# A change to a kernel

A Trainium2 kernel in Tile. Each change is traced through the code before it is run; then its result is given, and at the end why.

## The inputs

From the reference program:

~~~python
D_MODEL = 1024
BATCH = 1
SEQ = 256
DEPTH = 1
CHUNK = 64
POOL_GROUPS = 4
POOL_WINDOWS = (2, 4, 8, 16)
POOL_WIDTH = D_MODEL // 2
POOL_GROUP_DIM = POOL_WIDTH // POOL_GROUPS
SB_HEAD_DIM = 64
SB_HEADS = D_MODEL // 128
SB_WIDTH = SB_HEADS * SB_HEAD_DIM
SB_BLOCK = 128
MEM_LEN = 256
X_HEADS = 4
X_HEAD_DIM = D_MODEL // 16
X_WIDTH = X_HEADS * X_HEAD_DIM
N_BRANCHES = 3
D_FF = -(-8 * D_MODEL // (3 * 256)) * 256
RMS_EPS = 1e-6
IN_WIDTH = POOL_WIDTH + 3 * SB_WIDTH + X_WIDTH + N_BRANCHES * D_MODEL
HEAD_DIM = 64
MOBA_HEADS = 8
MOBA_BLOCK = 256
MOBA_TOPK = 3
DSA_HEADS = 8
DSA_MAX_TOPK = 256
IDX_HEADS = 8
IDX_DIM = 64
N_GROUPS = 4
EXPERTS_PER_GROUP = 8
N_EXPERTS = N_GROUPS * EXPERTS_PER_GROUP
EXPERT_TOPK = 2
EXPERT_FF = 512
DISPATCH_BLOCK = 256
Q_CHUNK = 128
ROPE_THETA = 10000.0
NEG = -1e30
MOBA_WIDTH = MOBA_HEADS * HEAD_DIM
DSA_WIDTH = DSA_HEADS * HEAD_DIM
IDX_SCALE = (IDX_HEADS * IDX_DIM) ** -0.5
IN_COLS = sum(IN_SIZES)
def setup_inputs(seed=0):
    out = dict(first_inputs(seed))
    for name, value in second_inputs(seed + 1).items():
        if name != "x":
            out[name + "_2"] = value
    return out
def setup_inputs(seed=0):
    import zlib
    import numpy as np
    out = dict(_drawn_inputs(seed))
    spreads = {}
    factors = {'pool_scale': 2.792,
     'norm_mem': 6.942,
     'norm_ffn_post': 3.063,
     'g_mix_2': 4.26,
     'g_ffn_2': 4.033,
     'b_group_2': 8.0,
     'b_expert_2': 16.01,
     'g_final_2': 8.093}
    for name, (base, spread) in spreads.items():
        noise = np.random.default_rng([zlib.crc32(name.encode()), seed]).standard_normal(out[name].shape)
        drawn = base * np.exp(spread * noise) if base else spread * noise
        out[name] = __import__('jax').numpy.asarray(drawn.astype(out[name].dtype))
    for name, factor in factors.items():
        out[name] = (out[name] * factor).astype(out[name].dtype)
    return out
~~~

## The kernel

This version passes the check below. Parts that the changes do not touch are left out, as marked.

~~~python
from contextlib import ExitStack
import numpy as np
import concourse.bass as bass
import concourse.tile as tile
from concourse import mybir
# ... lines 6 to 11 stand in the diff
AX = mybir.AxisListType
PSUM = bass.MemoryType.PSUM
P = 128
S = 256
D = 1024
NT = S // P
KT = D // P
# ... lines 19 to 23 left out
CAP = 32
NEG = -1e30
GONE = -3e38
EPS = 1e-6
# ... lines 28 to 31 left out
def DBG(name, ap):
    pass
# ... lines 34 to 43 left out
    off = 0
# ... lines 45 to 68 left out
_CONSTS = shape_constants()
@with_exitstack
def block_kernel(ctx: ExitStack, tc: tile.TileContext, A, out: bass.AP):
    nc = tc.nc
# ... lines 73 to 81 stand in the diff
        return psum.tile([P, 512], F32, name=n, tag="m", bufs=2)
# ... lines 83 to 89 stand in the diff
    ck = perm.tile([P, _CONSTS[0].shape[1]], F32, name="ck")
    half = perm.tile([P, 1], F32, name="half")
    nc.vector.memset(half, -0.5)
    nc.scalar.preload_act_table_set("natural_log_exp_and_others")
    def cst(n):
        o, w = CK_COLS[n]
        return ck[:, o:o + w]
    ident = cst("ident")
# ... lines 98 to 107 left out
    def wload(src, k, n):
        t = chunk_tile()
        v = t[:, :k * n].rearrange("p (k n) -> p k n", k=k)
        nc.sync.dma_start(out=v, in_=src)
        return v
    def rows(ap, r0, k, c0, n):
        return ap[r0:r0 + k * P, c0:c0 + n].rearrange("(k p) c -> p k c", p=P)
# ... lines 115 to 121 stand in the diff
        pool = order[homes["i"] % len(order)]
        homes["i"] += 1
        hi = pool.tile([P, a, b], F32R, name="whi", tag="whi", bufs=bufs[id(pool)])
        lo = pool.tile([P, a, b], F32R, name="wlo", tag="wlo", bufs=bufs[id(pool)])
        with ExitStack() as q:
# ... lines 127 to 130 left out
    def mm3(o, lh, rh, start, stop):
        nc.tensor.matmul(o, lhsT=lh[0], rhs=rh[0], start=start, stop=False)
        nc.tensor.matmul(o, lhsT=lh[0], rhs=rh[1], start=False, stop=False)
        nc.tensor.matmul(o, lhsT=lh[1], rhs=rh[0], start=False, stop=stop)
    def cut(act, k, tt):
        return act[0][:, k, tt * P:(tt + 1) * P], act[1][:, k, tt * P:(tt + 1) * P]
    def t_block(dst, pc, c0, k, act):
        for kt in range(k):
# ... lines 139 to 146 left out
    def ts_pieces(src, c0, n, after=(), free=0):
        kk = 2048 // n
# ... lines 149 to 156 left out
    def ts_mm(dst, pcs, act, tt):
        for k0, per, pc in pcs:
            for j in range(per):
                mm3(dst, cut(act, k0 + j, tt), (pc[0][:, j, :], pc[1][:, j, :]), k0 + j == 0, k0 + j == KT - 1)
    def ts_pair(src, c0, n, act, name, hold=1, after=(), free=0):
        o = acc_tile(name)
        kk = 2048 // n
        per = kk // 2
        group, npc, made = [], KT // per, 0
        for c in range(KT // kk):
            w = wload(rows(src, c * kk * P, kk, c0, n), kk, n)
            for h in range(2):
                group.append((c * kk + h * per, per, piece(w[:, h * per:(h + 1) * per, :], per, n,
                                                           after if made >= free else ())))
# ... lines 171 to 177 stand in the diff
    def rows_pieces(src, k0, n=2):
        w = wload(rows(src, k0 * P, n, 0, D), n, D)
        return [(k0 + j, piece(w[:, j, :].rearrange("p (h n) -> p h n", h=2), 2, 512)) for j in range(n)]
    def rows_mm(accs, pcs, get, nk, tt_major=False):
        if tt_major:
            for tt in range(NT):
# ... lines 184 to 205 stand in the diff
        nc.vector.tensor_scalar(out=m, in0=ss[:, 0:1], scalar1=ss[:, 1:2], scalar2=eps, op0=ALU.add, op1=ALU.add)
        r = small("rsr")
# ... lines 208 to 215 stand in the diff
            if hf == 0:
                nc.vector.tensor_scalar(out=n[:, cs], in0=n[:, cs], scalar1=r, scalar2=None, op0=ALU.mult)
            else:
                nc.vector.scalar_tensor_tensor(out=n[:, cs], in0=src[:, cs], scalar=r, in1=g[:, cs], op0=ALU.mult,
                                               op1=ALU.mult)
            b = m_tile("xtp")
            for j in range(4):
                kt = hf * 4 + j
                nc.tensor.transpose(b[:, j * P:(j + 1) * P], n[:, kt * P:(kt + 1) * P], ident)
            bv = b.rearrange("p (k t) -> p k t", k=4)
            ks, ts_ = slice(hf * 4, hf * 4 + 4), slice(tt * P, (tt + 1) * P)
# ... lines 227 to 238 stand in the diff
                                           op1=ALU.add)
    xst = ExitStack()
    xp = xst.enter_context(tc.tile_pool(name="xp", bufs=1, side="left"))
    def xt_tiles():
        return (xp.tile([P, KT, S], F32R, name="xhi", tag="xhi"), xp.tile([P, KT, S], F32R, name="xlo", tag="xlo"))
    def mg_tiles():
        return (dn.tile([P, KT, S], F32R, name="mgh", tag="mgh"), dn.tile([P, KT, S], F32R, name="mgl", tag="mgl"))
    w_in = A["w_in"][0]
    xt = xt_tiles()
    first = [normed_T(x[:, tt, :], g_pre, tt, *xt) for tt in range(NT)]
    s1 = ExitStack()
    mg1 = s1.enter_context(tc.tile_pool(name="mg1", bufs=1, side="left"))
    s2 = ExitStack()
    b1 = s2.enter_context(tc.tile_pool(name="b1", bufs=1, side="right"))
# ... lines 253 to 259 stand in the diff
    pscale = b1.tile([P, 4], F32, name="pscale")
    nc.sync.dma_start(out=pscale, in_=A["pool_scale"][0].rearrange("(g d) -> d g", d=P),
                        allow_slow_non_contiguous=True)
# ... lines 263 to 272 left out
    for tt in range(NT):
# ... lines 274 to 276 left out
    for g in range(4):
        bd = bands[g // 2][:, g % 2, :]
        gc = slice(g * P, (g + 1) * P)
        pm = m_tile("pm")
        nc.tensor.matmul(pm[:, 0:256], lhsT=pv[:, 0, gc], rhs=bd[:, 0:256], start=True, stop=False,
                         skip_group_check=True)
        nc.tensor.matmul(pm[:, 128:256], lhsT=pv[:, 1, gc], rhs=bd[:, 256:384], start=False, stop=True,
                         skip_group_check=True)
        mx = tmp.tile([P, S], F32, name="pmix", tag="xp")
        nc.scalar.activation(mx, pm[:, :S], AF.Copy)
        py = m_tile("py")
# ... lines 288 to 291 left out
    qT = b1.tile([P, 4, S], F32, name="qT")
    kT = b1.tile([P, 4, S], F32, name="kT")
    for dst, c0, sc in ((qT, 512, 0.125), (kT, 1024, 1.0)):
        for c in range(2):
            w = wload(rows(w_in, 0, KT, c0 + c * 256, 256), KT, 256)
            b = t_unit(w, xt, "qk")
# ... lines 298 to 304 stand in the diff
    nc.scalar.activation(xqT.rearrange("p a s -> p (a s)"), b, AF.Copy, scale=0.125)
    mt = mg_tiles()
    for tt in range(NT):
        normed_T(mem[tt], g_mem, tt, *mt)
    wkv = A["w_mem_kv"][0]
    w = wload(rows(wkv, 0, KT, 0, 256), KT, 256)
    b = t_unit(w, mt, "mk")
    mkT = b1.tile([P, 2, S], F32, name="mkT")
# ... lines 313 to 322 stand in the diff
            nc.tensor.matmul(z[:, j, 0:256], lhsT=kT[ks, hp, 0:P], rhs=qT[ks, hp, :], start=True, stop=True,
                             skip_group_check=True)
            nc.tensor.matmul(z[:, j, 256:384], lhsT=kT[ks, hp, P:S], rhs=qT[ks, hp, P:S], start=False, stop=True,
                             skip_group_check=True)
        e = tmp.tile([P, 2, 384], F32, name="se", tag="se", bufs=3)
        nc.scalar.activation(e, zv, AF.Abs)
        nc.scalar.activation(e, e, AF.Exp, scale=-1.0)
        nc.scalar.activation(e, e, AF.Ln, bias=1.0)
        nc.vector.scalar_tensor_tensor(out=e, in0=zv, scalar=0.0, in1=e, op0=ALU.max, op1=ALU.add)
        nc.vector.tensor_tensor(out=e, in0=e, in1=keep[:, None, :].to_broadcast([P, 2, 384]), op=ALU.mult)
        for j in range(2):
            nc.tensor.matmul(z[:, j, 0:256], lhsT=cst("tri"), rhs=e[:, j, 0:256], start=False, stop=True,
                             skip_group_check=True)
            nc.tensor.matmul(z[:, j, 128:256], lhsT=cst("one"), rhs=e[:, j, 256:384], start=False, stop=True,
                             skip_group_check=True)
            nc.tensor.matmul(z[:, j, 256:384], lhsT=cst("tri"), rhs=e[:, j, 256:384], start=False, stop=True,
                             skip_group_check=True)
# ... lines 340 to 343 left out
        for k, c0, c1, a0 in ((0, 0, 256, 0), (1, 128, 256, 256)):
# ... lines 345 to 351 left out
    for hp in range(2):
# ... lines 353 to 355 left out
            sc = m_tile("xs").rearrange("p (t k) -> p t k", t=2)
# ... lines 357 to 380 left out
        for kt in range(2):
# ... lines 382 to 420 left out
    for cc in range(3):
        gate1(cc)
    s2.close()
# ... lines 424 to 430 stand in the diff
    gate1(3)
    merge(branches, 1, mg1, True)
    def project(src, accs):
# ... lines 434 to 446 stand in the diff
    for tt in range(NT):
        post_norm_add(accs[tt], g_post, 4 * EPS, tt)
        first.append(normed_T(x[:, tt, :], g_pre, tt, *xt))
    DBG("x0", x)
    wfi, wfo = A["w_ffn_in"][0], A["w_ffn_out"][0]
    nf = DFF // 256
    hid = {}
    def glu(gb, ub):
        s = fp.tile([P, 512], F32, name="sl", tag="sl")
        nc.scalar.activation(s, gb, AF.Silu)
        h = fp.tile([P, 512], F32, name="hd", tag="hd")
        nc.vector.tensor_tensor(out=h, in0=ub, in1=s, op=ALU.mult)
        return h
    h0 = (fp.tile([P, 4, S], F32R, name="h0h", bufs=1), fp.tile([P, 4, S], F32R, name="h0l", bufs=1))
    gp = ts_pieces(wfi, 0, 512, first[0], 1)
# ... lines 462 to 472 stand in the diff
        ts_ = slice(tt * P, (tt + 1) * P)
        split_to(h0[0][:, :, ts_], h0[1][:, :, ts_], b.rearrange("p (k t) -> p k t", k=4))
    for j in range(4):
        hid[j] = (h0, j)
    accs = [acc_tile("fo") for _ in range(NT)]
# ... lines 478 to 483 left out
        hi = fp.tile([P, 2, S], F32R, name="hh", tag="hh", bufs=4)
# ... lines 485 to 497 left out
    g_post = gain_row(A["norm_ffn_post"][0])
    rows_mm(accs, rows_pieces(wfo, 2 * nf - 6) + rows_pieces(wfo, 2 * nf - 4) + rows_pieces(wfo, 2 * nf - 2),
            lambda kt: hid[kt], 2 * nf, tt_major=True)
# ... lines 501 to 511 stand in the diff
    first = []
    for tt in range(NT):
        post_norm_add(accs[tt], g_post, EPS, tt)
        first.append(normed_T(x[:, tt, :], g_pre, tt, *xt))
    DBG("x1", x)
    c2 = at.tile([P, _CONSTS[2].shape[1]], F32, name="c2")
    cneg = c2[:, 0:384]
    ctab = c2[:, 384:512].rearrange("p (t d) -> p t d", t=NT)
    stab = c2[:, 512:640].rearrange("p (t d) -> p t d", t=NT)
# ... lines 521 to 527 stand in the diff
                                in1=stab[:, tt, None, 0:32].to_broadcast([P, nh, 32]), op=ALU.mult)
# ... lines 529 to 542 stand in the diff
                nc.tensor.transpose(b[:, c * P:(c + 1) * P], rf[:, c * P:(c + 1) * P], ident)
# ... lines 544 to 552 stand in the diff
    pc = piece(w, KT, 72)
    kb_ = t_tile("kiwi")
    for kt in range(KT):
        mm3(kb_[:72, :S], (pc[0][:, kt, :], pc[1][:, kt, :]), (xt[0][:, kt, :], xt[1][:, kt, :]),
            kt == 0, kt == KT - 1)
    kw = tmp.tile([P, S], F32, name="kw", tag="ap", bufs=3)
    nc.scalar.activation(kw[:72, :], kb_[:72, :S], AF.Copy)
    b = m_tile("kwt")
    kwb = b[:, :144].rearrange("p (t c) -> p t c", t=NT)
    for tt in range(NT):
        nc.tensor.transpose(kwb[:, tt, :], kw[:72, tt * P:(tt + 1) * P], ident[:72, :72])
    kwt = tmp.tile([P, NT, 72], F32, name="kwtok", tag="kwtok", bufs=1)
# ... lines 565 to 571 stand in the diff
        rope_to(kr[:, 0:1, :], kwt[:, tt, None, 0:64], tt, 1)
# ... lines 573 to 581 stand in the diff
            b = m_tile("il")
            for tt, a0, a1 in SPANS:
                nc.tensor.matmul(b[:, a0:a1], lhsT=qiT[ks, h // 2, tt * P:(tt + 1) * P], rhs=kiT[ks, 0:a1 - a0],
                                 start=True, stop=True, skip_group_check=True)
            r = tmp.tile([P, 384], F32, name="irl", tag="ap", bufs=3)
# ... lines 587 to 590 left out
        for tt, a0, a1 in SPANS:
            for _ in range(TOPK // 8):
                m8 = tmp.tile([P, 8], F32, name="m8", tag="m8")
                nc.vector.max(out=m8, in_=score[:, a0:a1])
                nc.vector.match_replace(out=score[:, a0:a1], in_to_replace=m8, in_values=score[:, a0:a1],
                                        imm_value=GONE)
# ... lines 597 to 599 left out
    def attend(qT, kT, v, bias, name):
        oh = (mg2.tile([P, 4, S], F32R, name=name + "h"), mg2.tile([P, 4, S], F32R, name=name + "l"))
        for hp in range(4):
            sc = acc_tile("as")
            mx = tmp.tile([P, 4], F32, name="amx", tag="amx")
            nm = tmp.tile([P, 4], F32, name="anm", tag="anm")
            sm = tmp.tile([P, 4], F32, name="asm", tag="asm")
            rc = tmp.tile([P, 4], F32, name="arc", tag="arc")
            prs, pts = [], []
# ... lines 609 to 622 stand in the diff
            for j in range(2):
                for tt, a0, a1 in SPANS:
                    c = 2 * j + tt
                    nc.scalar.activation(prs[j][:, a0:a1], prs[j][:, a0:a1], AF.Exp, bias=nm[:, c:c + 1],
                                         accum_out=sm[:, c:c + 1])
# ... lines 628 to 640 left out
            for k, c0, c1, a0 in ((0, 0, 256, 0), (1, 128, 256, 256)):
                for j in range(2):
                    ps = slice(j * 64, j * 64 + 64)
                    hc = slice((2 * hp + j) * 64, (2 * hp + j + 1) * 64)
                    nc.tensor.matmul(ob[ps, c0:c1], lhsT=v[:, k, hc], rhs=pts[j][:, a0:a0 + c1 - c0], start=(k == 0),
                                     stop=(k == 1), skip_group_check=True)
# ... lines 647 to 658 stand in the diff
    for cc in range(4):
        for br in range(2):
            w = wload(rows(w2in, 0, KT, 3656 + br * 1024 + cc * 256, 256), KT, 256)
            b = t_unit(w, xt, "gate")
# ... lines 663 to 673 stand in the diff
    nc.sync.dma_start(out=wr[:, :, 0:4], in_=A["w_group_2"][0].rearrange("(k p) c -> p k c", p=P))
    nc.sync.dma_start(out=wr[:, :, 8:40], in_=A["w_expert_2"][0].rearrange("(k p) c -> p k c", p=P))
    nc.sync.dma_start(out=br_[:, 0:4], in_=bcast_rows(A["b_group_2"][0], 4))
    nc.sync.dma_start(out=br_[:, 8:40], in_=bcast_rows(A["b_expert_2"][0], 32))
# ... lines 678 to 695 stand in the diff
        rows_mm(accs, rows_pieces(A["w_out_2"][0], 2 * c), get, KT)
# ... lines 697 to 783 stand in the diff
    gs = ptile([P, NT], "gs")
    den = ptile([P, NT], "den")
    gt = ptile([P, NT, 32], "gt")
    for tt in range(NT):
# ... lines 788 to 795 left out
    for tt in range(NT):
        nc.vector.tensor_scalar(out=gt[:, tt, :], in0=gt[:, tt, :], scalar1=den[:, tt:tt + 1], scalar2=None,
                                op0=ALU.mult)
    gov = ptile([P, NT, 32], "gov")
# ... lines 800 to 807 stand in the diff
    nc.vector.tensor_copy(cnt, cmx)
    w1d, w3d, w2d = A["w1_2"][0], A["w3_2"][0], A["w2_2"][0]
    slots_of.update(list=rings, i=0)
    def eload(src, e=4):
# ... lines 812 to 815 left out
    for g in range(8):
        es = slice(g * 4, g * 4 + 4)
        xs = xs_next
        hb = acc_tile("hb")
        for i, wd in enumerate((w1d, w3d)):
            for kt in range(KT):
# ... lines 822 to 840 stand in the diff
            nc.vector.tensor_tensor(out=pg[:, tt], in0=pms[g][:, tt],
                                    in1=gt[:, tt, es, None].to_broadcast([P, 4, CAP]), op=ALU.mult)
# ... lines 843 to 850 stand in the diff
                w = eload(w2d[es, ft * P:(ft + 1) * P, hf * 512:(hf + 1) * 512].rearrange("e p n -> p e n"))
                for e in range(4):
                    ps = slice(e * 32, e * 32 + 32)
                    nc.tensor.matmul(yb[ps, :], lhsT=hT[:, ft, ps], rhs=w[:, e, :], start=(ft == 0), stop=(ft == 3),
                                     skip_group_check=True, tile_position=(0, e * 32))
            nc.scalar.activation(y[:, hf * 512:(hf + 1) * 512], yb, AF.Copy)
            for tt in range(NT):
# ... lines 858 to 860 left out
                xa = x[:, tt, hf * 512:(hf + 1) * 512]
                nc.vector.tensor_tensor(out=xa, in0=xa, in1=cb, op=ALU.add)
    cv = nc.values_load(cnt[0:1, 0:1], min_val=0, max_val=S)
    with tc.If(cv > CAP):
        xT = dn.tile([P, KT, S], F32, name="ovx", tag="mgl")
        for tt in range(NT):
            for hf in range(2):
                b = m_tile("ovt")
# ... lines 869 to 882 stand in the diff
                    for kt in range(KT):
                        nc.tensor.matmul(b[:, :S], lhsT=wt[:, kt, :], rhs=xT[:, kt, :], start=(kt == 0),
                                         stop=(kt == KT - 1))
                    bs.append(b)
                s = dn.tile([P, 512], F32, name="ms", tag="sqscr", bufs=1)
                nc.scalar.activation(s[:, :S], bs[0][:, :S], AF.Silu)
                nc.vector.tensor_tensor(out=hh[:, f, :], in0=bs[1][:, :S], in1=s[:, :S], op=ALU.mult)
# ... lines 890 to 908 stand in the diff
        "w_x_o", "w_out", "norm_mix_post", "norm_ffn_pre", "w_ffn_in", "w_ffn_out", "norm_ffn_post", "g_mix_2",
        "w_in_2", "w_proj_a_2", "w_proj_b_2", "w_out_2", "g_ffn_2", "w_group_2", "b_group_2", "w_expert_2",
        "b_expert_2", "w1_2", "w3_2", "w2_2", "g_final_2"]
# ... lines 912 to 928 left out
~~~

## The check

Each version is built for the chip and then run in the instruction-level simulator with its race detector on. The run must end, and the outputs must be finite and agree with the reference within bounds. A version can fail by a data race, a semaphore race, a deadlock, NaN or inf, wrong values, a read of memory that it has not written, or a refusal by the build. The simulator fills memory that was never written with NaN and refuses most reads of bytes that still belong to an earlier tile. Tile gives a tile its slot at its first write; tiles of one tag take their slots in the order in which the code first writes them, while other ready work may be reordered; a deadlock over slots is found when the kernel is built.

## Change 1, to the kernel above

~~~diff
--- before.py
+++ after.py
@@ -6,6 +6,7 @@
 from concourse._compat import with_exitstack
 F32 = mybir.dt.float32
 F32R = mybir.dt.float32r
+BF16 = mybir.dt.bfloat16
 I32 = mybir.dt.int32
 AF = mybir.ActivationFunctionType
 ALU = mybir.AluOpType
@@ -73,9 +74,16 @@
     perm = ctx.enter_context(tc.tile_pool(name="perm", bufs=1, side="left"))
     dn = ctx.enter_context(tc.tile_pool(name="dense", bufs=1, side="left"))
     ring = ctx.enter_context(tc.tile_pool(name="ring", bufs=4, side="left"))
+    ust = ExitStack()
+    upp = ust.enter_context(tc.tile_pool(name="up", bufs=1, side="left"))
     psum = ctx.enter_context(tc.tile_pool(name="psum", bufs=2, space=PSUM))
+    ast = ExitStack()
+    accp = ast.enter_context(tc.tile_pool(name="accp", bufs=2, space=PSUM))
     def acc_tile(n):
-        return psum.tile([P, 2, 512], F32, name=n, tag="acc", bufs=2)
+        if accp is None:
+            return [acc1.tile([P, 512], F32, name=n, tag="acc", bufs=4) for _ in range(2)]
+        z = accp.tile([P, 2, 512], F32, name=n, tag="acc", bufs=2)
+        return [z[:, 0, :], z[:, 1, :], z]
     def t_tile(n):
         return psum.tile([P, 512], F32, name=n, tag="t", bufs=2)
     def m_tile(n):
@@ -83,7 +91,7 @@
     def bcast_rows(ap, n):
         return bass.AP(tensor=ap.tensor, offset=ap.offset, ap=[[0, P], [1, n]])
     def gain_row(ap):
-        g = dn.tile([P, D], F32, name="grow", tag="grow", bufs=2)
+        g = upp.tile([P, D], F32, name="grow", tag="grow", bufs=2)
         nc.sync.dma_start(out=g, in_=bcast_rows(ap, D))
         return g
     x = perm.tile([P, NT, D], F32, name="x")
@@ -115,7 +123,7 @@
     def split_to(hi, lo, src):
         a = nc.scalar.activation(hi, src, AF.Copy)
         return a, nc.vector.tensor_tensor(out=lo, in0=src, in1=hi.bitcast(F32), op=ALU.subtract)
-    homes = {"list": [(dn, 3)], "i": 0}
+    homes = {"list": [(dn, 2), (upp, 1)], "i": 0}
     def piece(v, a, b, after=()):
         order = [p for p, n in homes["list"] for _ in range(n)]
         bufs = dict((id(p), n) for p, n in homes["list"])
@@ -171,7 +179,7 @@
                 made += 1
                 if len(group) == hold or made == npc:
                     for tt in range(NT):
-                        ts_mm(o[:, tt, :n], group, act, tt)
+                        ts_mm(o[tt][:, :n], group, act, tt)
                     group = []
                     hold = 1
         return o
@@ -184,22 +192,29 @@
                 for h in range(2):
                     for kt, pc in pcs:
                         act, kk = get(kt)
-                        mm3(accs[tt][:, h, :], cut(act, kk, tt), (pc[0][:, h, :], pc[1][:, h, :]), kt == 0,
+                        mm3(accs[tt][h], cut(act, kk, tt), (pc[0][:, h, :], pc[1][:, h, :]), kt == 0,
                             kt == nk - 1)
             return
         for kt, pc in pcs:
             act, kk = get(kt)
             for tt in range(NT):
                 for h in range(2):
-                    mm3(accs[tt][:, h, :], cut(act, kk, tt), (pc[0][:, h, :], pc[1][:, h, :]), kt == 0, kt == nk - 1)
+                    mm3(accs[tt][h], cut(act, kk, tt), (pc[0][:, h, :], pc[1][:, h, :]), kt == 0, kt == nk - 1)
+    scr_i = [0]
+    def scr_tile(n):
+        scr_i[0] += 1
+        return (dn, upp)[scr_i[0] % 2].tile([P, D], F32, name=n, tag="scr")
     def small(n, w=1):
         return dn.tile([P, w], F32, name=n, tag=f"sm_{n}", bufs=4)
+    def halves(src):
+        return [src[:, 0:512], src[:, 512:1024]]
+    def square(src, ss):
+        scr = dn.tile([P, 512], F32, name="sqscr", tag="sqscr", bufs=1)
+        nc.scalar.activation(scr, src, AF.Square, scale=1.0 / 32.0, accum_out=ss)
     def sumsq(src):
         ss = small("ss", 2)
         for h in range(2):
-            scr = dn.tile([P, 512], F32, name="sqscr", tag="sqscr", bufs=1)
-            nc.scalar.activation(scr, src[:, h * 512:(h + 1) * 512], AF.Square, scale=1.0 / 32.0,
-                                 accum_out=ss[:, h:h + 1])
+            square(src[h], ss[:, h:h + 1])
         return ss
     def rstd_of(ss, eps):
         m = small("rsm")
@@ -208,8 +223,8 @@
         nc.gpsimd.tensor_tensor(out=r, in0=m, in1=half, op=ALU.pow)
         return r
     def normed_T(src, g, tt, hi, lo):
-        n = dn.tile([P, D], F32, name="ntok", tag="scr", bufs=2)
-        r = rstd_of(sumsq(src), EPS)
+        n = scr_tile("ntok")
+        r = rstd_of(sumsq(halves(src)), EPS)
         nc.vector.tensor_tensor(out=n[:, :512], in0=src[:, :512], in1=g[:, :512], op=ALU.mult)
         for hf in range(2):
             cs = slice(hf * 512, (hf + 1) * 512)
@@ -227,12 +242,11 @@
             last = split_to(hi[:, ks, ts_], lo[:, ks, ts_], bv)
         return last
     def post_norm_add(acc, g, eps, tt):
-        a = acc.rearrange("p h n -> p (h n)")
-        u = dn.tile([P, D], F32, name="pn", tag="scr", bufs=2)
-        r = rstd_of(sumsq(a), eps)
+        u = scr_tile("pn")
+        r = rstd_of(sumsq(acc), eps)
         for hf in range(2):
             cs = slice(hf * 512, (hf + 1) * 512)
-            nc.vector.tensor_tensor(out=u[:, cs], in0=a[:, cs], in1=g[:, cs], op=ALU.mult)
+            nc.vector.tensor_tensor(out=u[:, cs], in0=acc[hf], in1=g[:, cs], op=ALU.mult)
         for hf in range(2):
             cs = slice(hf * 512, (hf + 1) * 512)
             nc.vector.scalar_tensor_tensor(out=x[:, tt, cs], in0=u[:, cs], scalar=r, in1=x[:, tt, cs], op0=ALU.mult,
@@ -253,7 +267,7 @@
     tmp = s2.enter_context(tc.tile_pool(name="b1t", bufs=2, side="right"))
     o = ts_pair(w_in, 0, 512, xt, "pps", hold=3, after=first[0], free=1)
     pv = b1.tile([P, NT, 512], F32, name="pv", tag="v")
-    nc.vector.tensor_copy(pv, o)
+    nc.vector.tensor_copy(pv, o[2])
     nc.sync.dma_start(out=ck[:, P:], in_=A["c0"][:, P:])
     wmix = b1.tile([P, 4, P], F32, name="wmix")
     nc.sync.dma_start(out=wmix, in_=A["w_pool_mix"][0].rearrange("g c d -> c g d"))
@@ -298,7 +312,7 @@
             nc.scalar.activation(dst[:, 2 * c:2 * c + 2, :].rearrange("p a s -> p (a s)"), b, AF.Copy, scale=sc)
     v = b1.tile([P, NT, 512], F32, name="v", tag="v")
     o = ts_pair(w_in, 1536, 512, xt, "vps")
-    nc.vector.tensor_copy(v, o)
+    nc.vector.tensor_copy(v, o[2])
     w = wload(rows(w_in, 0, KT, 2048, 256), KT, 256)
     b = t_unit(w, xt, "xq")
     xqT = b1.tile([P, 2, S], F32, name="xqT")
@@ -313,10 +327,10 @@
     nc.vector.tensor_copy(mkT.rearrange("p a s -> p (a s)"), b)
     o = ts_pair(wkv, 256, 256, mt, "mvps")
     mv = b1.tile([P, NT, 256], F32, name="mv")
-    nc.vector.tensor_copy(mv, o[:, :, :256])
+    nc.vector.tensor_copy(mv, o[2][:, :, :256])
     sb = (mg1.tile([P, 4, S], F32R, name="sbh", tag="sbh"), mg1.tile([P, 4, S], F32R, name="sbl", tag="sbl"))
     for hp in range(4):
-        z = acc_tile("z")
+        z = acc_tile("z")[2]
         zv = z[:, :, :384]
         for j in range(2):
             ks = slice(j * 64, j * 64 + 64)
@@ -424,7 +438,7 @@
     s2 = ExitStack()
     px = s2.enter_context(tc.tile_pool(name="px", bufs=1, side="right", reuse_waits="tile"))
     ringb = s2.enter_context(tc.tile_pool(name="ringb", bufs=2, side="right", reuse_waits="tile"))
-    homes.update(list=[(dn, 3), (px, 3)], i=0)
+    homes.update(list=[(dn, 2), (upp, 1), (px, 3)], i=0)
     slots_of.update(list=[(ring, 4), (ringb, 2)], i=0)
     g_post = gain_row(A["norm_mix_post"][0])
     merge(branches, 0, mg1, True)
@@ -434,13 +448,16 @@
         get = lambda kt: (mg, kt)
         rows_mm(accs, rows_pieces(src, 0), get, KT)
         rows_mm(accs, rows_pieces(src, 2) + rows_pieces(src, 4) + rows_pieces(src, 6), get, KT, tt_major=True)
+    ast.close()
+    accp = None
+    acc1 = ctx.enter_context(tc.tile_pool(name="acc1", bufs=4, space=PSUM, reuse_waits="tile"))
     accs = [acc_tile("wo") for _ in range(NT)]
     project(A["w_out"][0], accs)
     s1.close()
     s1 = ExitStack()
     fp = s1.enter_context(tc.tile_pool(name="ffn", bufs=2, side="left", reuse_waits="tile"))
     px3 = s1.enter_context(tc.tile_pool(name="px3", bufs=1, side="left", reuse_waits="tile"))
-    homes.update(list=[(dn, 3), (px, 3), (px3, 1)], i=0)
+    homes.update(list=[(dn, 2), (upp, 1), (px, 3), (px3, 1)], i=0)
     g_pre = gain_row(A["norm_ffn_pre"][0])
     xt = xt_tiles()
     first = []
@@ -462,11 +479,11 @@
     up = ts_pieces(wfi, DFF, 512, first[0])
     gu = [acc_tile("gu0") for _ in range(NT)]
     for tt in range(NT):
-        ts_mm(gu[tt][:, 0, :], gp, xt, tt)
-        ts_mm(gu[tt][:, 1, :], up[:3], xt, tt)
-    for tt in range(NT):
-        ts_mm(gu[tt][:, 1, :], up[3:], xt, tt)
-        h = glu(gu[tt][:, 0, :], gu[tt][:, 1, :])
+        ts_mm(gu[tt][0], gp, xt, tt)
+        ts_mm(gu[tt][1], up[:3], xt, tt)
+    for tt in range(NT):
+        ts_mm(gu[tt][1], up[3:], xt, tt)
+        h = glu(gu[tt][0], gu[tt][1])
         b = m_tile("h0t")
         for j in range(4):
             nc.tensor.transpose(b[:, j * P:(j + 1) * P], h[:, j * P:(j + 1) * P], ident)
@@ -501,11 +518,13 @@
     s2.close()
     s1.close()
     s2 = ExitStack()
+    atb = s2.enter_context(tc.tile_pool(name="at2b", bufs=1, side="right", reuse_waits="tile"))
+    rop = s2.enter_context(tc.tile_pool(name="at2r", bufs=2, side="right", reuse_waits="tile"))
     at = s2.enter_context(tc.tile_pool(name="at2", bufs=1, side="right", reuse_waits="tile"))
     tmp = s2.enter_context(tc.tile_pool(name="at2t", bufs=2, side="right", reuse_waits="tile"))
     s1 = ExitStack()
     px = s1.enter_context(tc.tile_pool(name="px2", bufs=1, side="left", reuse_waits="tile"))
-    homes.update(list=[(dn, 3), (px, 3)], i=0)
+    homes.update(list=[(dn, 2), (upp, 1), (px, 3)], i=0)
     slots_of.update(list=[(ring, 4)], i=0)
     g_pre = gain_row(A["g_mix_2"][0])
     xt = xt_tiles()
@@ -521,7 +540,7 @@
     w2in = A["w_in_2"][0]
     def rope_to(dst, src, tt, nh):
         t1 = dst
-        t2 = tmp.tile([P, nh, 64], F32, name="r2", tag="r2")
+        t2 = rop.tile([P, nh, 64], F32, name="r2", tag="r2")
         cb = ctab[:, tt, None, :].to_broadcast([P, nh, 64])
         nc.vector.tensor_tensor(out=t1, in0=src, in1=cb, op=ALU.mult)
         nc.vector.tensor_tensor(out=t2[:, :, 0:32], in0=src[:, :, 32:64],
@@ -529,14 +548,14 @@
         nc.vector.tensor_tensor(out=t2[:, :, 32:64], in0=src[:, :, 0:32],
                                 in1=stab[:, tt, None, 32:64].to_broadcast([P, nh, 32]), op=ALU.mult)
         nc.gpsimd.tensor_tensor(out=dst, in0=t1, in1=t2, op=ALU.add)
-    def rope_heads(c0, scale, name, *how):
+    def rope_heads(c0, scale, name, pool, *how):
         o = ts_pair(w2in, c0, 512, xt, name, *how)
         if how:
             nc.sync.dma_start(out=c2, in_=A["c2"])
-        dst = at.tile([P, 4, S], F32, name=name, tag="qk", bufs=4)
+        dst = pool.tile([P, 4, S], F32, name=name, tag="qk", bufs=2)
         for tt in range(NT):
-            r = tmp.tile([P, 8, 64], F32, name="rr", tag="rr")
-            rope_to(r, o[:, tt, :].rearrange("p (h d) -> p h d", h=8), tt, 8)
+            r = rop.tile([P, 8, 64], F32, name="rr", tag="rr")
+            rope_to(r, o[tt].rearrange("p (h d) -> p h d", h=8), tt, 8)
             b = m_tile("rt")
             rf = r.rearrange("p h d -> p (h d)")
             for c in range(4):
@@ -544,9 +563,9 @@
             nc.scalar.activation(dst[:, :, tt * P:(tt + 1) * P], b.rearrange("p (c t) -> p c t", c=4), AF.Copy,
                                  scale=scale)
         return dst
-    qiT = rope_heads(3072, 1.0, "qiT", 4, first[0], 1)
+    qiT = rope_heads(3072, 1.0, "qiT", at, 4, first[0], 1)
     s1.close()
-    homes.update(list=[(dn, 3)], i=0)
+    homes.update(list=[(dn, 2), (upp, 1)], i=0)
     s1 = ExitStack()
     mg2 = s1.enter_context(tc.tile_pool(name="mg2", bufs=1, side="left", reuse_waits="tile"))
     w = wload(rows(w2in, 0, KT, 3584, 72), KT, 72)
@@ -565,7 +584,7 @@
     nc.vector.tensor_copy(kwt, kwb)
     wi = at.tile([P, NT, 8], F32, name="wi")
     nc.vector.tensor_scalar(out=wi, in0=kwt[:, :, 64:72], scalar1=float(IDX_SCALE), scalar2=None, op0=ALU.mult)
-    kiT = at.tile([P, S], F32, name="kiT")
+    kiT = atb.tile([P, S], F32, name="kiT")
     b = m_tile("kit")
     for tt in range(NT):
         kr = tmp.tile([P, 2, 64], F32, name="kr", tag="kr")
@@ -573,9 +592,9 @@
         nc.vector.tensor_copy(kr[:, 1, :], kr[:, 0, :])
         nc.tensor.transpose(b[:, tt * P:(tt + 1) * P], kr.rearrange("p a d -> p (a d)"), ident)
     nc.scalar.activation(kiT, b[:, :S], AF.Copy)
-    score = at.tile([P, 384], F32, name="score")
+    score = atb.tile([P, 384], F32, name="score")
     SPANS = ((0, 0, P), (1, P, 384))
-    sbias = at.tile([P, 384], F32, name="sbias")
+    sbias = atb.tile([P, 384], F32, name="sbias")
     def index_scores():
         for h in range(8):
             ks = slice((h % 2) * 64, (h % 2) * 64 + 64)
@@ -609,14 +628,14 @@
             for j in range(2):
                 ks = slice(j * 64, j * 64 + 64)
                 for tt, a0, a1 in SPANS:
-                    nc.tensor.matmul(sc[:, j, a0:a1], lhsT=qT[ks, hp, tt * P:(tt + 1) * P],
+                    nc.tensor.matmul(sc[j][:, a0:a1], lhsT=qT[ks, hp, tt * P:(tt + 1) * P],
                                      rhs=kT[ks, hp, 0:a1 - a0], start=True, stop=True, skip_group_check=True)
             for j in range(2):
                 pr = tmp.tile([P, 384], F32, name="ap", tag="ap", bufs=3)
                 prs.append(pr)
                 for tt, a0, a1 in SPANS:
                     c = 2 * j + tt
-                    nc.vector.tensor_tensor_reduce(out=pr[:, a0:a1], in0=sc[:, j, a0:a1], in1=bias[:, a0:a1],
+                    nc.vector.tensor_tensor_reduce(out=pr[:, a0:a1], in0=sc[j][:, a0:a1], in1=bias[:, a0:a1],
                                                    scale=1.0, scalar=GONE, op0=ALU.add, op1=ALU.max,
                                                    accum_out=mx[:, c:c + 1])
             nc.vector.tensor_scalar(out=nm, in0=mx, scalar1=-1.0, scalar2=None, op0=ALU.mult)
@@ -647,12 +666,13 @@
             split_to(oh[0][:, hp, :], oh[1][:, hp, :], ob[:, :S])
         return oh
     qkv = {}
-    for name, c0 in (("b", 1536), ("a", 0)):
-        qT = rope_heads(c0, 0.125, "qT" + name)
-        kT = rope_heads(c0 + 512, 1.0, "kT" + name)
+    for name, c0, pool in (("b", 1536, atb), ("a", 0, at)):
+        qT = rope_heads(c0, 0.125, "qT" + name, pool)
+        kT = rope_heads(c0 + 512, 1.0, "kT" + name, pool)
         o = ts_pair(w2in, c0 + 1024, 512, xt, "v" + name)
-        v = at.tile([P, NT, 512], F32, name="v" + name)
-        nc.vector.tensor_copy(v, o)
+        v = pool.tile([P, NT, 512], F32, name="v" + name)
+        for tt in range(NT):
+            nc.vector.tensor_copy(v[:, tt, :], o[tt])
         qkv[name] = (qT, kT, v)
     outs = {name: attend(*qkv[name], bias, "o" + name) for name, bias in (("b", sbias), ("a", cneg))}
     tg = {}
@@ -663,11 +683,11 @@
             t = mg2.tile([P, 512], F32, name="tg", tag="tg", bufs=8)
             nc.scalar.activation(t, b, AF.Tanh, scale=0.5)
             tg[br, cc] = t
-    gf = gain_row(A["g_ffn_2"][0])
-    gl_ = gain_row(A["g_final_2"])
     wr = perm.tile([P, KT, 40], F32, name="wr")
     br_ = perm.tile([P, 40], F32, name="br")
     gk = perm.tile([P, KT], F32, name="gk")
+    glk = perm.tile([P, KT], F32, name="glk")
+    nc.sync.dma_start(out=glk, in_=A["g_final_2"].rearrange("(k p) -> p k", p=P), allow_slow_non_contiguous=True)
     nc.vector.memset(wr, 0.0)
     nc.vector.memset(br_, -2e38)
     nc.sync.dma_start(out=gk, in_=A["g_ffn_2"][0].rearrange("(k p) -> p k", p=P), allow_slow_non_contiguous=True)
@@ -678,18 +698,25 @@
     nc.vector.tensor_tensor(out=wr, in0=wr, in1=gk[:, :, None].to_broadcast([P, KT, 40]), op=ALU.mult)
     gsel = perm.tile([P, NT, 8], F32, name="gsel")
     esel = perm.tile([P, NT, 8], F32, name="esel")
+    onesb = perm.tile([P, 2, P], BF16, name="onesb")
+    nc.vector.tensor_copy(onesb[:, 0, :], cst("one"))
+    nc.vector.tensor_copy(onesb[:, 1, :], cst("before"))
     nc.vector.memset(gsel, 3e38)
     nc.vector.memset(esel, 3e38)
     s2.close()
-    ring2 = ctx.enter_context(tc.tile_pool(name="ring2", bufs=6, side="right", reuse_waits="tile"))
+    ring2b = ctx.enter_context(tc.tile_pool(name="ring2b", bufs=2, side="right", reuse_waits="tile"))
+    ring2r = ctx.enter_context(tc.tile_pool(name="ring2r", bufs=1, side="right", reuse_waits="tile"))
+    ring2 = ctx.enter_context(tc.tile_pool(name="ring2", bufs=3, side="right", reuse_waits="tile"))
     branches = ((A["w_proj_a_2"][0], 4, outs["a"]), (A["w_proj_b_2"][0], 4, outs["b"]))
     mg = mg_tiles()
     for hf in range(2):
         merge(branches, hf, mg2, False)
     s1.close()
     xst.close()
-    ring3 = ctx.enter_context(tc.tile_pool(name="ring3", bufs=6, side="left", reuse_waits="tile"))
-    rings = [(ring2, 6), (ring3, 6), (ring, 4)]
+    ust.close()
+    homes.update(list=[(dn, 2)], i=0)
+    ring3 = ctx.enter_context(tc.tile_pool(name="ring3", bufs=9, side="left", reuse_waits="tile"))
+    rings = [(ring2r, 1), (ring2b, 2), (ring2, 3), (ring3, 9), (ring, 4)]
     accs = [acc_tile("wo2") for _ in range(NT)]
     get = lambda kt: (mg, kt)
     for c in range(3):
@@ -697,87 +724,82 @@
     rows_mm(accs, rows_pieces(A["w_out_2"][0], 6), get, KT, tt_major=True)
     nt = dn.tile([P, NT, D], F32, name="nt", tag="mgh")
     lg = perm.tile([P, NT, 40], F32, name="lg")
-    for tt in range(NT):
-        a = accs[tt].rearrange("p h n -> p (h n)")
-        xT = dn.tile([P, KT, P], F32, name="xT", tag="scr", bufs=2)
+    def to_logits(tt):
+        xT = dn.tile([P, KT, P], F32, name="xT", tag=("scr", "whi")[tt], bufs=1 + tt)
+        ss = small("ss", 2)
         for hf in range(2):
             cs = slice(hf * 512, (hf + 1) * 512)
-            nc.vector.scalar_tensor_tensor(out=x[:, tt, cs], in0=a[:, cs], scalar=0.5, in1=x[:, tt, cs],
-                                           op0=ALU.mult, op1=ALU.add)
+            xv = x[:, tt, cs]
+            nc.vector.scalar_tensor_tensor(out=xv, in0=accs[tt][hf], scalar=0.5, in1=xv, op0=ALU.mult, op1=ALU.add)
+            square(xv, ss[:, hf:hf + 1])
             b = m_tile("xtp2")
             for j in range(4):
                 kt = hf * 4 + j
                 nc.tensor.transpose(b[:, j * P:(j + 1) * P], x[:, tt, kt * P:(kt + 1) * P], ident)
-            nc.scalar.activation(xT[:, hf * 4:hf * 4 + 4, :], b.rearrange("p (k t) -> p k t", k=4), AF.Copy)
-        r = rstd_of(sumsq(x[:, tt, :]), EPS)
+            nc.vector.tensor_copy(xT[:, hf * 4:hf * 4 + 4, :], b.rearrange("p (k t) -> p k t", k=4))
+        r = rstd_of(ss, EPS)
         lb = t_tile("lg")
         for kt in range(KT):
             nc.tensor.matmul(lb[:, :40], lhsT=xT[:, kt, :], rhs=wr[:, kt, :], start=(kt == 0), stop=(kt == KT - 1))
         nc.vector.scalar_tensor_tensor(out=lg[:, tt, :], in0=lb[:, :40], scalar=r, in1=br_, op0=ALU.mult, op1=ALU.add)
-        nc.vector.scalar_tensor_tensor(out=nt[:, tt, :], in0=x[:, tt, :], scalar=r, in1=gf, op0=ALU.mult,
-                                       op1=ALU.mult)
-    DBG("x2", x)
+        nc.scalar.activation(nt[:, tt, :], x[:, tt, :], AF.Copy, scale=r)
     def ptile(shape, n):
         return perm.tile(shape, F32, name=n)
-    with tc.high_priority():
-        gm8 = ptile([P, NT, 8], "gm8")
-        for tt in range(NT):
-            nc.vector.max(out=gm8[:, tt, :], in_=lg[:, tt, 0:8])
-        nc.vector.tensor_copy(gsel[:, :, 0:1], gm8[:, :, 0:1])
-        grep = ptile([P, NT, 8], "grep")
-        for tt in range(NT):
-            nc.vector.match_replace(out=grep[:, tt, :], in_to_replace=gsel[:, tt, :], in_values=lg[:, tt, 0:8],
-                                    imm_value=GONE)
-        gneg = ptile([P, NT, 4], "gneg")
-        nc.vector.tensor_scalar(out=gneg, in0=grep[:, :, 0:4], scalar1=-2.9e38, scalar2=NEG, op0=ALU.is_gt,
+    gm8, em8 = ptile([P, NT, 8], "gm8"), ptile([P, NT, 8], "em8")
+    grep, gneg = ptile([P, NT, 8], "grep"), ptile([P, NT, 4], "gneg")
+    em, erep = ptile([P, NT, 32], "em"), ptile([P, NT, 32], "erep")
+    oh = perm.tile([P, NT, 32], BF16, name="oh")
+    off, rk = ptile([P, NT, 32], "off"), ptile([P, NT, 32], "rk")
+    def route(tt):
+        nc.vector.max(out=gm8[:, tt, :], in_=lg[:, tt, 0:8])
+        nc.vector.tensor_copy(gsel[:, tt, 0:1], gm8[:, tt, 0:1])
+        nc.vector.match_replace(out=grep[:, tt, :], in_to_replace=gsel[:, tt, :], in_values=lg[:, tt, 0:8],
+                                imm_value=GONE)
+        nc.vector.tensor_scalar(out=gneg[:, tt, :], in0=grep[:, tt, 0:4], scalar1=-2.9e38, scalar2=NEG, op0=ALU.is_gt,
                                 op1=ALU.mult)
-        em = ptile([P, NT, 32], "em")
-        em8 = ptile([P, NT, 8], "em8")
-        for tt in range(NT):
-            nc.vector.tensor_tensor(out=em[:, tt, :].rearrange("p (g j) -> p g j", g=4),
-                                    in0=lg[:, tt, 8:40].rearrange("p (g j) -> p g j", g=4),
-                                    in1=gneg[:, tt, :, None].to_broadcast([P, 4, 8]), op=ALU.add)
-            nc.vector.max(out=em8[:, tt, :], in_=em[:, tt, :])
-        nc.vector.tensor_copy(esel[:, :, 0:2], em8[:, :, 0:2])
-        erep = ptile([P, NT, 32], "erep")
-        for tt in range(NT):
-            nc.vector.match_replace(out=erep[:, tt, :], in_to_replace=esel[:, tt, :], in_values=em[:, tt, :],
-                                    imm_value=GONE)
-        oh = erep
-        nc.vector.tensor_scalar(out=oh, in0=erep, scalar1=-2.9e38, scalar2=None, op0=ALU.is_lt)
+        nc.vector.tensor_tensor(out=em[:, tt, :].rearrange("p (g j) -> p g j", g=4),
+                                in0=lg[:, tt, 8:40].rearrange("p (g j) -> p g j", g=4),
+                                in1=gneg[:, tt, :, None].to_broadcast([P, 4, 8]), op=ALU.add)
+        nc.vector.max(out=em8[:, tt, :], in_=em[:, tt, :])
+        nc.vector.tensor_copy(esel[:, tt, 0:2], em8[:, tt, 0:2])
+        nc.vector.match_replace(out=erep[:, tt, :], in_to_replace=esel[:, tt, :], in_values=em[:, tt, :],
+                                imm_value=GONE)
+        nc.vector.tensor_scalar(out=oh[:, tt, :], in0=erep[:, tt, :], scalar1=-2.9e38, scalar2=None, op0=ALU.is_lt)
         rb = t_tile("rank")
-        nc.tensor.matmul(rb[:, 0:32], lhsT=cst("before"), rhs=oh[:, 0, :], start=True, stop=True,
-                         skip_group_check=True)
-        nc.tensor.matmul(rb[:, 32:64], lhsT=cst("one"), rhs=oh[:, 0, :], start=True, stop=False,
-                         skip_group_check=True)
-        nc.tensor.matmul(rb[:, 32:64], lhsT=cst("before"), rhs=oh[:, 1, :], start=False, stop=True,
-                         skip_group_check=True)
-        off = ptile([P, NT, 32], "off")
-        nc.vector.tensor_scalar(out=off, in0=oh, scalar1=-1000.0, scalar2=1000.0, op0=ALU.mult, op1=ALU.add)
-        rk = ptile([P, NT, 32], "rk")
-        nc.vector.tensor_tensor(out=rk.rearrange("p t e -> p (t e)"), in0=rb[:, 0:64],
-                                in1=off.rearrange("p t e -> p (t e)"), op=ALU.add)
-    pms = {}
-    def slots(g):
+        for k in range(tt + 1):
+            nc.tensor.matmul(rb[:, 0:32], lhsT=onesb[:, k == tt, :], rhs=oh[:, k, :], start=(k == 0), stop=(k == tt))
+        nc.vector.tensor_scalar(out=off[:, tt, :], in0=oh[:, tt, :], scalar1=-1000.0, scalar2=1000.0, op0=ALU.mult,
+                                op1=ALU.add)
+        nc.vector.tensor_tensor(out=rk[:, tt, :], in0=rb[:, 0:32], in1=off[:, tt, :], op=ALU.add)
+    pms, gats = {}, {}
+    def slots(g, tt):
         es = slice(g * 4, g * 4 + 4)
-        pm = perm.tile([P, NT, 4, CAP], F32, name="pm", tag="pm", bufs=2)
-        for tt in range(NT):
-            nc.vector.tensor_tensor(out=pm[:, tt], in0=rk[:, tt, es, None].to_broadcast([P, 4, CAP]),
-                                    in1=cst("iota")[:, None, :].to_broadcast([P, 4, CAP]), op=ALU.is_equal)
-        xs = dn.tile([P, KT, P], F32, name="xs", tag="whi", bufs=3)
+        if tt == 0:
+            pms[g] = perm.tile([P, NT, 4, CAP], F32, name="pm", tag="pm", bufs=2)
+            gats[g] = [m_tile("gat") for _ in range(2)]
+        pm = pms[g][:, tt]
+        nc.vector.tensor_tensor(out=pm, in0=rk[:, tt, es, None].to_broadcast([P, 4, CAP]),
+                                in1=cst("iota")[:, None, :].to_broadcast([P, 4, CAP]), op=ALU.is_equal)
+        if tt == NT - 1:
+            xs = dn.tile([P, KT, P], F32, name="xs", tag="whi", bufs=2)
         for hf in range(2):
-            b = m_tile("gat")
+            b = gats[g][hf]
             for j in range(4):
                 kt = hf * 4 + j
-                for tt in range(NT):
-                    nc.tensor.matmul(b[:, j * P:(j + 1) * P], lhsT=nt[:, tt, kt * P:(kt + 1) * P],
-                                     rhs=pm[:, tt].rearrange("p e s -> p (e s)"), start=(tt == 0),
-                                     stop=(tt == NT - 1))
-            nc.scalar.activation(xs[:, hf * 4:hf * 4 + 4, :], b.rearrange("p (k t) -> p k t", k=4), AF.Copy)
-        pms[g] = pm
-        return xs
+                nc.tensor.matmul(b[:, j * P:(j + 1) * P], lhsT=nt[:, tt, kt * P:(kt + 1) * P],
+                                 rhs=pm.rearrange("p e s -> p (e s)"), start=(tt == 0 and j == 0),
+                                 stop=(tt == NT - 1), skip_group_check=True)
+            if tt == NT - 1:
+                ks = slice(hf * 4, hf * 4 + 4)
+                nc.vector.tensor_tensor(out=xs[:, ks, :], in0=b.rearrange("p (k t) -> p k t", k=4),
+                                        in1=gk[:, ks, None].to_broadcast([P, 4, P]), op=ALU.mult)
+        return xs if tt == NT - 1 else None
     with tc.high_priority():
-        xs_next = slots(0)
+        for tt in range(NT):
+            to_logits(tt)
+            route(tt)
+            xs_next = slots(0, tt)
+    DBG("x2", x)
     nneg = ptile([P, NT, 2], "nneg")
     nc.vector.tensor_scalar(out=nneg[:, :, 0:1], in0=gm8[:, :, 0:1], scalar1=-1.0, scalar2=None, op0=ALU.mult)
     nc.vector.tensor_scalar(out=nneg[:, :, 1:2], in0=em8[:, :, 0:1], scalar1=-1.0, scalar2=None, op0=ALU.mult)
@@ -800,8 +822,8 @@
     nc.vector.tensor_scalar(out=gov, in0=rk, scalar1=float(CAP), scalar2=None, op0=ALU.is_ge)
     nc.vector.tensor_tensor(out=gov, in0=gov, in1=gt, op=ALU.mult)
     rc = t_tile("count")
-    nc.tensor.matmul(rc[:, 0:32], lhsT=cst("one"), rhs=oh[:, 0, :], start=True, stop=False, skip_group_check=True)
-    nc.tensor.matmul(rc[:, 0:32], lhsT=cst("one"), rhs=oh[:, 1, :], start=False, stop=True, skip_group_check=True)
+    for tt in range(NT):
+        nc.tensor.matmul(rc[:, 0:32], lhsT=onesb[:, 0, :], rhs=oh[:, tt, :], start=(tt == 0), stop=(tt == NT - 1))
     cmx = ptile([1, 1], "cmx")
     nc.vector.tensor_reduce(out=cmx, in_=rc[0:1, 0:32], axis=AX.X, op=ALU.max)
     cnt = perm.tile([1, 1], I32, name="cnt")
@@ -822,19 +844,19 @@
                 w = eload(wd[es, kt * P:(kt + 1) * P, :].rearrange("e p n -> p e n"))
                 for e in range(4):
                     ps = slice(e * 32, e * 32 + 32)
-                    nc.tensor.matmul(hb[ps, i, :], lhsT=xs[:, kt, ps], rhs=w[:, e, :], start=(kt == 0),
+                    nc.tensor.matmul(hb[i][ps, :], lhsT=xs[:, kt, ps], rhs=w[:, e, :], start=(kt == 0),
                                      stop=(kt == KT - 1), skip_group_check=True, tile_position=(0, e * 32))
         s = dn.tile([P, 512], F32, name="ms", tag="sqscr", bufs=1)
-        nc.scalar.activation(s, hb[:, 0, :], AF.Silu)
+        nc.scalar.activation(s, hb[0], AF.Silu)
         mw = dn.tile([P, 4, 512], F32, name="mw", tag="mgl")
         h = mw[:, 0, :]
-        nc.vector.tensor_tensor(out=h, in0=hb[:, 1, :], in1=s, op=ALU.mult)
+        nc.vector.tensor_tensor(out=h, in0=hb[1], in1=s, op=ALU.mult)
         b = m_tile("hT")
         for j in range(4):
             nc.tensor.transpose(b[:, j * P:(j + 1) * P], h[:, j * P:(j + 1) * P], ident)
         hT = mw[:, 1, :].rearrange("p (f s) -> p f s", f=4)
         nc.scalar.activation(mw[:, 1, :], b, AF.Copy)
-        pg = perm.tile([P, NT, 4, CAP], F32, name="pg", tag="pg", bufs=1)
+        pg = mw[:, 3, 0:S].rearrange("p (t e s) -> p t e s", t=NT, e=4)
         gT = mw[:, 2, 0:S]
         b = m_tile("gTb")
         for tt in range(NT):
@@ -843,8 +865,9 @@
             nc.tensor.transpose(b[:, tt * P:(tt + 1) * P], pg[:, tt].rearrange("p e s -> p (e s)"), ident)
         nc.vector.tensor_copy(gT, b[:, :S])
         if g < 7:
-            xs_next = slots(g + 1)
-        y = dn.tile([P, D], F32, name="ysb", tag="wlo", bufs=3)
+            for tt in range(NT):
+                xs_next = slots(g + 1, tt)
+        y = dn.tile([P, D], F32, name="ysb", tag="wlo", bufs=2)
         for hf in range(2):
             yb = t_tile("yb")
             for ft in range(4):
@@ -869,14 +892,15 @@
                 for j in range(4):
                     kt = hf * 4 + j
                     nc.tensor.transpose(b[:, j * P:(j + 1) * P], nt[:, tt, kt * P:(kt + 1) * P], ident)
-                nc.vector.tensor_copy(xT[:, hf * 4:hf * 4 + 4, tt * P:(tt + 1) * P],
-                                      b.rearrange("p (k t) -> p k t", k=4))
+                ks = slice(hf * 4, hf * 4 + 4)
+                nc.vector.tensor_tensor(out=xT[:, ks, tt * P:(tt + 1) * P], in0=b.rearrange("p (k t) -> p k t", k=4),
+                                        in1=gk[:, ks, None].to_broadcast([P, 4, P]), op=ALU.mult)
         with tc.For_i(0, NE, 1) as ei:
-            hh = dn.tile([P, 4, S], F32, name="ovh", tag="scr", bufs=2)
+            hh = dn.tile([P, 4, S], F32, name="ovh", tag="scr")
             for f in range(4):
                 bs = []
                 for wd in (w1d, w3d):
-                    wt = dn.tile([P, KT, P], F32, name="ovw", tag="whi", bufs=3)
+                    wt = dn.tile([P, KT, P], F32, name="ovw", tag="whi", bufs=2)
                     nc.sync.dma_start(out=wt, in_=wd[bass.ds(ei, 1), :, f * P:(f + 1) * P].rearrange(
                         "o (k p) n -> p (o k) n", p=P))
                     b = t_tile("ovb")
@@ -890,19 +914,29 @@
             for hf in range(2):
                 o = acc_tile("ovo")
                 for f in range(4):
-                    wt = dn.tile([P, 512], F32, name="ovw2", tag="wlo", bufs=3)
+                    wt = dn.tile([P, 512], F32, name="ovw2", tag="wlo", bufs=2)
                     nc.sync.dma_start(out=wt, in_=w2d[bass.ds(ei, 1), f * P:(f + 1) * P,
                                                       hf * 512:(hf + 1) * 512].rearrange("o p n -> p (o n)"))
                     for tt in range(NT):
-                        nc.tensor.matmul(o[:, tt, :], lhsT=hh[:, f, tt * P:(tt + 1) * P], rhs=wt, start=(f == 0),
+                        nc.tensor.matmul(o[tt], lhsT=hh[:, f, tt * P:(tt + 1) * P], rhs=wt, start=(f == 0),
                                          stop=(f == 3))
                 for tt in range(NT):
                     xa = x[:, tt, hf * 512:(hf + 1) * 512]
-                    nc.vector.scalar_tensor_tensor(out=xa, in0=o[:, tt, :], scalar=gov[:, tt, bass.ds(ei, 1)],
+                    nc.vector.scalar_tensor_tensor(out=xa, in0=o[tt], scalar=gov[:, tt, bass.ds(ei, 1)],
                                                    in1=xa, op0=ALU.mult, op1=ALU.add)
-    for tt in range(NT):
-        r = rstd_of(sumsq(x[:, tt, :]), EPS)
-        fo = dn.tile([P, D], F32, name="fo", tag="wlo", bufs=3)
+    gl_ = dn.tile([P, D], F32, name="gl", tag="scr")
+    dg = dn.tile([P, KT, P], F32, name="dg", tag="whi", bufs=2)
+    nc.vector.tensor_tensor(out=dg, in0=ident[:, None, :].to_broadcast([P, KT, P]),
+                            in1=glk[:, :, None].to_broadcast([P, KT, P]), op=ALU.mult)
+    gb = acc_tile("gb")
+    for hf in range(2):
+        nc.tensor.matmul(gb[hf], lhsT=cst("one"), rhs=dg[:, hf * 4:hf * 4 + 4, :].rearrange("p k n -> p (k n)"),
+                         start=True, stop=True)
+    for hf in range(2):
+        nc.vector.tensor_copy(gl_[:, hf * 512:(hf + 1) * 512], gb[hf])
+    for tt in range(NT):
+        r = rstd_of(sumsq(halves(x[:, tt, :])), EPS)
+        fo = dn.tile([P, D], F32, name="fo", tag="wlo", bufs=2)
         nc.vector.scalar_tensor_tensor(out=fo, in0=x[:, tt, :], scalar=r, in1=gl_, op0=ALU.mult, op1=ALU.mult)
         nc.sync.dma_start(out=out[0, tt * P:(tt + 1) * P, :], in_=fo)
 _INS = ["x", "mem", "norm_mix_pre", "w_in", "w_pool_mix", "pool_scale", "w_pool_o", "w_sb_o", "norm_mem", "w_mem_kv",
~~~

### Trace

1. The hunks in order.
- BF16 is added.
- Pool `upp` (left stack) and PSUM pool `accp` are added; `acc_tile` now returns a list.
- `grow` moves to `upp`, and `homes` becomes dn 2 plus upp 1.
- `ts_pair`, `rows_mm`, `sumsq` and `post_norm_add` index lists, and `normed_T` passes `halves(src)` to `sumsq`; tag `scr` alternates between `dn` and `upp`.
- The first block reads `o[2]`.
- `accp` closes and `acc1` opens, with four one-bank slots.
- `gu` indexes lists; `atb` and `rop` take over some tiles of `at` and `tmp`; `attend` uses `sc[j]`.
- `glk` and `onesb` are added; `ring2` is split and `ring3` gets 9 buffers.
- The routing is rewritten as `to_logits(tt)`, `route(tt)` and `slots(g, tt)`.
- The expert loop moves `pg` into `mw`, the overflow path multiplies by `gk`, and `gl_` is built through PSUM.

2. Does PSUM still fit? `psum` holds tag `t` with 2 banks and tag `m` with 2 banks. `accp` holds 2 tiles of 2 banks. That makes 8, the bank count the Trainium skill gives for each partition. After `ast.close()`, `acc1` holds 4 one-bank slots, again 8 in total. The closure `acc_tile` sees `accp = None` and `acc1`, both variables of the enclosing function, before `accs = [acc_tile("wo") ...]`. This fits.

3. Do callers match the list? Before the switch there are three entries, and `o[2]` or `acc_tile("z")[2]` gives the whole tile; `o[2][:, :, :256]` keeps its old shape. After the switch there are two entries. `rope_heads` uses `o[tt]`, the v copies use `o[tt]` for tt 0 and 1, `attend` uses `sc[j]`, and the experts use `hb[i]`. `project` receives `accs` of two lists and indexes `accs[tt][h]`. No printed use after the switch takes index 2.

4. Do slots of tag `acc` suffice? `accs` for two token tiles takes 4 one-bank tiles, which is exactly 4 buffers. In the FFN, `gu` takes 4 and is drained by `glu` before `accs` "fo" needs its slots. Writes to "fo" come after the reads of `gu` in code order, so the release does not depend on "fo". That closes.

5. Are pools closed in stack order? On the left the order is perm, dn, ring, up, xp, then the `s1` pools. The closes are `s1.close()`, `xst.close()`, `ust.close()`, so `up` is on top when it goes. `homes` then names `dn` alone, so the "wo2" pieces no longer use `upp`. `scr_tile` is not called after that; `xT` and `gl_` name `dn` directly.

6. Are the new matmul operands legal? `onesb` and `oh` are both bf16, holding 0 or 1, written by `nc.vector` before use, and the result goes to fp32 PSUM. In `route(0)` k runs over 0 alone, with `onesb[:, 1, :]` ("before"). In `route(1)` k=0 takes "one" and k=1 takes "before". That reproduces the old ranks for both tiles. `gsel[:, tt, 1:8]` still comes from the memset 3e38.

7. Does the packed accumulation in `slots` keep its bits? The tile `b` is one bank of 512 fp32. At tt=0, j=0 has start true and clears the bits of the whole bank; j=1..3 then overwrite their own 128 columns where bits are clear; at tt=1 all four add. This is the idiom the Trainium skill's PSUM page allows: the start flag only on the first matmul in the bank, with disjoint columns. The values hold, provided the bank stays with this tile from tt=0 to tt=1.

8. Who holds tag `m` over that span? `m_tile` is `psum.tile([P, 512], F32, name=n, tag="m", bufs=2)`. `slots(0, 0)` runs `gats[g] = [m_tile("gat") for _ in range(2)]`, and its hf loop at tt=0 writes `gats[0][0]` and then `gats[0][1]`. Each tile gets its slot at this first write, so both slots of tag `m` are occupied. The reads that end their life, `nc.vector.tensor_tensor(out=xs[:, ks, :], in0=b...)`, stand under `if tt == NT - 1`, so they happen only in `slots(0, 1)`.

9. What is written to tag `m` between the two calls? The loop is `for tt in range(NT): to_logits(tt); route(tt); xs_next = slots(0, tt)`. By hand:
- tt=0: `to_logits(0)` writes two "xtp2" tiles. Each is drained by `nc.vector.tensor_copy(xT[...], ...)`, so slots 0 and 1 come back. `route(0)` uses only tag `t`. `slots(0, 0)` fills both slots with the two "gat" tiles, neither of them read yet.
- tt=1: `to_logits(1)` calls `m_tile("xtp2")` for hf=0, and its first transpose needs a slot of tag `m`. Both belong to "gat" tiles still awaiting their tt=1 matmuls and reads. The transpose waits for a release.

10. Can the release come without that transpose? The "gat" tiles are released after the last accessor in `slots(0, 1)`. Its matmuls need `pm` of tt=1, which reads `rk[:, 1]`. `rk[:, 1]` comes from `rb` and `off`, both from `oh[:, 1]`, which goes back through `erep`, `em` and `lg[:, 1]`. `lg[:, 1]` is written from `lb`, whose matmuls read `xT`, and `xT` is copied from the waiting "xtp2" tile. The cycle is xtp2(1) → xT → lg → rk → pm → gat reads → slot → xtp2(1).

11. Could reordering avoid it? Tiles of one tag are first written in code order, so xtp2(1) cannot take a slot before the two "gat" tiles. Conversely, delaying the "gat" writes keeps xtp2(1) behind them. `tc.high_priority()` changes priority, not this order. The shared tag has no third buffer, and `to_logits(1)` uses tag `m` without exception. The cycle holds on every schedule.

12. Remaining places, briefly. For `slots(g + 1, tt)` inside the expert loop, both tt calls run back to back with no `m_tile` between them, so that use closes. `pg` in `mw[:, 3, 0:S]` is 256 columns as [2, 4, 32] and does not overlap `gT` in `mw[:, 2]`. `gl_` is ones times diag(glk), whose column sums broadcast the gain to all partitions, in two one-bank matmuls. `nt` now lacks the gain, and both `xs` and the overflow `xT` multiply by `gk`. No fault shows there.

13. SBUF space: the left-out tiles keep a total from being formed; the printed moves mostly exchange buffers between pools (dn 3 to dn 2 plus upp 1, ring2 and ring3 regrouped from 12 to 15 after `up` and `xp` close). No refusal follows from the printed lines.

14. Weighing: the one certain fault is the slot cycle on PSUM tag `m` between the two "gat" tiles of group 0 and "xtp2" of the second token tile. It does not depend on data or timing. The forecast is that the build's scheduling finds no slot that can ever be freed and reports a deadlock before any simulation.

Verdict before the run: it deadlocks (chance of passing: 3 in 100).

### Result

The version deadlocked.

~~~text
DeadlockException: Deadlock detected!
Tile wchunk_6574 (needed by I-6575, InstDMACopy from kernel.py::836) is waiting for a slot of tag 'w' of pool 'ring2r' (bufs=1); all of that tag's slots are held by wchunk_6418.
Tile wchunk_6588 (needed by I-6589, InstDMACopy from kernel.py::836) is waiting for a slot of tag 'w' of pool 'ring2b' (bufs=2); all of that tag's slots are held by wchunk_6424, wchunk_6430.
Tile wchunk_6600 (needed by I-6601, InstDMACopy from kernel.py::836) is waiting for a slot of tag 'w' of pool 'ring2' (bufs=3); all of that tag's slots are held by wchunk_6436, wchunk_6442, wchunk_6448.
Tile wchunk_6627 (needed by I-6628, InstDMACopy from kernel.py::836) is waiting for a slot of tag 'w' of pool 'ring3' (bufs=9); all of that tag's slots are held by wchunk_6454, wchunk_6460, wchunk_6466, wchunk_6472, wchunk_6478, wchunk_6484, wchunk_6490, wchunk_6496, wchunk_6502.
Tile wchunk_6681 (needed by I-6682, InstDMACopy from kernel.py::836) is waiting for a slot of tag 'w' of pool 'ring' (bufs=4); all of that tag's slots are held by wchunk_6508, wchunk_6556, wchunk_6562, wchunk_6568.
Tile pm_6733 (needed by I-6736, InstTensorTensor from kernel.py::781) is waiting for a slot of tag 'pm' (without tag= or offset=, a tile's tag is its name) of pool 'perm' (bufs=2); all of that tag's slots are held by pm_6313, pm_6530.
Tile xtp2_6330 (needed by I-6331, InstMatmult from kernel.py::738) is waiting for a slot of tag 'm' of pool 'psum' (bufs=2); all of that tag's slots are held by gat_6314, gat_6315.
If the tiles on a line above must be live at the same time, raise bufs= for their tag or give some of them another tag.
  line 959, in kernel: with tile.TileContext(nc, schedule_with_timeline_sim=True) as tc:
~~~

## Trying a fix

Step 10 found it: xtp2_6330 is the second token tile's transpose target; gat_6314 and gat_6315 hold tag 'm' (bufs=2). The `wchunk` and `pm_6733` lines are queued work behind that cycle. Moving "xtp2" to tag `t` breaks it and keeps the interleaving.

~~~diff
--- before.py
+++ after.py
@@ -733,5 +733,5 @@
             nc.vector.scalar_tensor_tensor(out=xv, in0=accs[tt][hf], scalar=0.5, in1=xv, op0=ALU.mult, op1=ALU.add)
             square(xv, ss[:, hf:hf + 1])
-            b = m_tile("xtp2")
+            b = t_tile("xtp2")
             for j in range(4):
                 kt = hf * 4 + j
~~~

Tag `t` then serves xtp2, xtp2, lg and rank for each token tile; each is drained by a copy or vector operation that needs no later `t` tile, so its two slots always come back. No `m` tile is written between the two `slots(0, tt)` calls. PSUM stays at eight banks. Remaining risk: values or races that the deadlock hid, since scheduling never finished. Chance of passing: 82 in 100.

The patched version passed the check.

The run confirms that moving "xtp2" to tag `t` removes the deadlock and that values and races hold in the simulator; the patched version was not run on a chip. The patch cures the fault and keeps the change. "xtp2" now shares two slots with "lg" and "rank". Calling `slots(0, tt)` in a loop of its own, after the loop over `to_logits` and `route`, would also break the cycle, at the cost of the interleaving; that version was not run.

## Why change 1 failed

The rule is Tile's: tiles of one tag get slots in code order, at first write, and a slot comes back only after its tile's last access. Before the change, both token tiles' logits were finished before `slots(0)` ran, and each "gat" tile was filled and copied out within one pass of the hf loop, so no open accumulator met an "xtp2" tile.

On a chip. The build stops while the instructions are being ordered, so no program exists and nothing reaches a chip.

The trace in hindsight. Steps 8 to 11 decided it, and they hold: the message names the "xtp2" tile that waits and the two "gat" tiles that hold the slots in step 10's cycle, and neither reordering nor `tc.high_priority()` broke it, as step 11 said.

Step 13 formed no total because tiles are left out; the patched version, with the same pools, shows that space suffices. Step 7's accumulation, step 6's ranks and step 12's gains are carried by the patched version too, so the check accepts them there. The trace named no second fault, and the run showed none.

To carry over. When a change keeps a tile live longer, as here an accumulator from one trip of a loop to the next, count the slots of its tag against the tiles of that tag that the code first writes between its first write and its last access, and check whether that access depends on one that finds no slot. This holds for a tile of an SBUF pool as for one of a PSUM pool.
